# A change to a kernel

A Trainium2 kernel in raw Bass. Each change is traced through the code before it is run; then its result is given, and at the end why.

## The inputs

From the reference program:

~~~python
D_MODEL = 1024
BATCH = 1
SEQ = 256
DEPTH = 2
CTX_LEN = 256
GRID_W = 64
MLA_HEADS = 8
QK_NOPE_DIM = 64
QK_ROPE_DIM = 32
QK_HEAD_DIM = QK_NOPE_DIM + QK_ROPE_DIM
V_HEAD_DIM = 64
Q_LORA_RANK = 256
KV_LORA_RANK = 128
MLA_OUT = MLA_HEADS * V_HEAD_DIM
CONV_DIM = 512
CONV_K = 3
IN_SPLITS = [Q_LORA_RANK,
             Q_LORA_RANK + KV_LORA_RANK,
             Q_LORA_RANK + KV_LORA_RANK + QK_ROPE_DIM,
             Q_LORA_RANK + KV_LORA_RANK + QK_ROPE_DIM + CONV_DIM,
             Q_LORA_RANK + KV_LORA_RANK + QK_ROPE_DIM + 2 * CONV_DIM]
D_IN = Q_LORA_RANK + KV_LORA_RANK + QK_ROPE_DIM + 3 * CONV_DIM
KV_COL_START = Q_LORA_RANK
KV_COL_END = Q_LORA_RANK + KV_LORA_RANK + QK_ROPE_DIM
MIX_WIDTH = MLA_OUT + CONV_DIM
D_FF = 2816
N_MOD = 9
ROPE_BASE = 10000.0
EPS = 1e-6
Q_BLOCK = 128
ATTN_SCALE = 1.0 / math.sqrt(QK_HEAD_DIM)
DEPTH_2 = 1
D_MIX = D_MODEL
ML_HEADS = 4
ML_HEAD_DIM = 128
ML_WIDTH = ML_HEADS * ML_HEAD_DIM
HG_HEADS = 4
CONV_W = 3
def setup_inputs(seed=0):
    out = dict(first_inputs(seed))
    for name, value in second_inputs(seed + 1).items():
        if name != "x":
            out[name + "_2"] = value
    return out
def setup_inputs(seed=0):
    import zlib
    import numpy as np
    out = dict(_drawn_inputs(seed))
    spreads = {}
    factors = {'ctx': 3.245,
     'b_ada': 3.037,
     'q_norm_w': 8.0,
     'kv_norm_w': 8.0,
     'norm1_w_2': 2.976,
     'mlstm_norm_w_2': 14.704,
     'hgrn_lb_logits_2': 8.0,
     'hgrn_norm_w_2': 3.113,
     'norm2_w_2': 6.541}
    for name, (base, spread) in spreads.items():
        noise = np.random.default_rng([zlib.crc32(name.encode()), seed]).standard_normal(out[name].shape)
        drawn = base * np.exp(spread * noise) if base else spread * noise
        out[name] = __import__('jax').numpy.asarray(drawn.astype(out[name].dtype))
    for name, factor in factors.items():
        out[name] = (out[name] * factor).astype(out[name].dtype)
    return out
~~~

## The kernel

This version passes the check below. Parts that the changes do not touch are left out, as marked.

~~~python
from contextlib import ExitStack
import numpy as np
import concourse.bass as bass
from concourse import mybir
F32 = mybir.dt.float32
F32R = mybir.dt.float32r
U32 = mybir.dt.uint32
ACT = mybir.ActivationFunctionType
ALU = mybir.AluOpType
AX_X = mybir.AxisListType.X
P = 128
D = 1024
KC = D // P
CTX, LAT = 256, 256
T = CTX + LAT
FF = 2816
FC = FF // P
DEPTH = 2
N_MOD, N_MOD_2 = 9, 6
HEADS, NOPE, ROPE, VD = 8, 64, 32, 64
# ... lines 21 to 23 left out
GRID = 64
# ... lines 25 to 31 left out
N_SCALED = 3
MH = 4
MSCALE = P ** -0.5
# ... lines 35 to 53 left out
UP = FC
GROUPS = (KC, KC, FC - 2 * KC)
# ... lines 56 to 120 left out
def build_program(nc, stream, sides_in, columns_in, cond_in, x_in, ctx2_in, params_in, consts_in, out, until=None):
    with ExitStack() as stack:
        def sb(name, shape):
            return stack.enter_context(nc.sbuf_tensor(name, shape, F32))
        raw = [sb(f"raw{s}", [P, KC, UNIT]) for s in range(RING)]
        x = sb("x", [P, KC, T])
        squares = sb("squares", [P, 4, T])
# ... lines 128 to 137 left out
        gates = sb("gates", [P, KC, 2])
# ... lines 139 to 141 left out
        scaled, rms = scratch[:, 0:N_SCALED, :], scratch[:, N_SCALED, :]
        column_products = [scratch[:, 2 * c:2 * c + 2, :].rearrange("p a t -> p (a t)") for c in range(2)]
        shift_strip = sb("shift_strip", [P, KC, 36])
        w_hi = stack.enter_context(nc.sbuf_tensor("w_hi", [P, 2, KC, P], F32R))
        w_lo = stack.enter_context(nc.sbuf_tensor("w_lo", [P, 2, KC, P], F32R))
        with ExitStack() as shared:
            h_hi = shared.enter_context(nc.sbuf_tensor("h_hi", [P, KC, T], F32R))
            h_lo = shared.enter_context(nc.sbuf_tensor("h_lo", [P, KC, T], F32R))
            hidden_hi = shared.enter_context(nc.sbuf_tensor("hidden_hi", [P, FC, T], F32R))
            hidden_lo = shared.enter_context(nc.sbuf_tensor("hidden_lo", [P, FC, T], F32R))
        h = sb("h", [P, 2 * KC, T])
        arena = sb("arena", [P, 2 * FC, T])
        bank = [stack.enter_context(nc.psum_tensor(f"bank{b}", [P, 512], F32)) for b in range(8)]
        sems = {}
        def sem(name):
            if name not in sems:
                sems[name] = stack.enter_context(nc.semaphore(name))
            return sems[name]
# ... lines 160 to 176 left out
        unit_begun = sem("unit_begun")
        half_begun = sem("half_begun")
        half_high = sem("half_high")
        half_ready = sem("half_ready")
        loaded = sem("inputs_loaded")
        x_updated = sem("x_updated")
# ... lines 183 to 188 left out
        NORM_AT = {name: n for n, (name, _, _) in enumerate(NORMS)}
        UPDATED = {name: updates for name, updates, _ in NORMS}
        START = {name: t0 for name, _, t0 in NORMS}
        OUT_BANK = (2, 3, 6, 7, 0, 1, 2, 3)
        PAIR_BANKS = ((0, 1), (2, 3), (6, 7))
        ROW_BANK, TURN_BANK = 4, 5
        TURNED_BANK = (6, 7, 0, 1)
# ... lines 196 to 212 left out
        def raw_parts(name, kc=KC):
# ... lines 214 to 216 left out
        THEN = {"norm20": ("in0", 0), "norm30": ("up20", 0), "norm11": ("up11", 0), "norm21": ("in1", 0), "norm31": ("up21", 0)}
        TAIL = FC - KC
        areas = [((lambda kc: h_hi[:, kc, :]), (lambda kc: h_lo[:, kc, :])),
# ... lines 220 to 231 stand in the diff
        def raw_units(name):
            return 0 if name not in DELAYED else FIRST_RAW if name == "norm10" else RAW_UNITS
        BIAS_BANK = 5
# ... lines 235 to 248 left out
        IN_BANK = (0, 1, 2, 3) + (6, 7, 2, 3) * 3
# ... lines 250 to 253 left out
        class Chain:
# ... lines 255 to 262 left out
            def link(self, instruction):
                self.wait(self.mark(instruction))
# ... lines 265 to 324 left out
        HALVES_BEFORE_UP = DEPTH * (2 * (2 * UP + 8 * len(GROUPS)) + 16 + 8) + 1 + len(HALVES_B) + 8
        gate_h = column_slots.rearrange("p s (k t) -> p (s k) t", t=LAT)
        DECAY_STEPS = (16, 17, 18, 19)
        V_HALVES = [n for n, (name, _) in enumerate(HALVES_B) if name.endswith("_v")]
# ... lines 329 to 340 stand in the diff
            return not (isinstance(n, int) and n == 0)
        def spread(j, rows):
            return const("ident", j, 1, rows=rows).broadcast_to([rows, P])
        def lat_valid(direction, c):
# ... lines 345 to 364 left out
        def _(sp):
# ... lines 366 to 369 left out
            for n in range(n_units):
                if n >= RING:
                    sp.wait_ge(unit_begun, n + 2 - RING)
# ... lines 373 to 405 left out
        def _(pe):
            class At:
                half, turned, norms, delayed, biased = 0, 0, 0, 0, 0
            def side_sum(j):
# ... lines 410 to 419 left out
                for kc in range(KC):
                    g = 32 * (kc % 4)
                    last = nc.tensor.matmul(bank[ROW_BANK][g:g + 32, 0:UNIT], cond[:, kc, strip], side_raw[j][:, kc, :],
                                            start=pos == 0 and kc < 4, stop=pos == len(BATCHES[b]) - 1 and kc >= 4,
                                            skip_group_check=True)
# ... lines 425 to 437 left out
            def split_product(acc, half, operand, chunks, first_chunk=0, begins_unit=False, start=True, stop=True):
                pe.wait_ge(half_high, half + 1)
                buffer = At.half % 2
                hi, lo = operand
                for kc in range(chunks):
                    for n, v in enumerate((hi, lo)):
                        last = nc.tensor.matmul(acc, w_hi[:, buffer, kc, :], v(first_chunk + kc), start=start and kc == n == 0,
                                                stop=False)
                        if kc == 0 and n == 0:
                            last.then_inc(half_begun, 1)
                        if kc == 0 and n == 1 and begins_unit:
                            last.then_inc(unit_begun, 1)
                pe.wait_ge(half_ready, half + 1)
# ... lines 451 to 456 stand in the diff
                last = [None, None]
                for step in range(KC + 2):
                    for sub, kc in ((0, step), (1, step - 2)):
                        if not 0 <= kc < KC:
                            continue
                        if kc == 0:
                            pe.wait_ge(half_ready, At.half + sub + 1)
                        if sub == 0:
                            await_chunk("h_high", kc)
                        hi, lo = operands[sub]
                        for n, (w, v) in enumerate(((w_hi, hi), (w_lo, hi), (w_hi, lo))):
                            if sub == 0 and n == 2:
                                await_chunk("h_ready", kc)
                            last[sub] = nc.tensor.matmul(accs[sub], w[:, (At.half + sub) % 2, kc, :], v(kc), start=kc == n == 0,
                                                         stop=kc == KC - 1 and n == 2)
                            if kc == n == 0 and sub < units:
                                last[sub].then_inc(unit_begun, 1)
                            if sub == 1 and step == KC - 1 and n == 0:
                                last[sub].then_inc(half_begun, 1)
                At.half += 2
                return last
            def normed(t0, area=0):
                hi, lo = areas[area]
                return (lambda kc: hi(kc)[:, t0:]), (lambda kc: lo(kc)[:, t0:])
# ... lines 481 to 496 left out
            def first_unit(unit, accs, at):
                hi, lo = normed(0, RAW_AREA["norm10"])
                if unit == FIRST_RAW - 1:
                    pe.wait_ge(sem("scale_moved"), 1)
                for sub in range(2):
                    pe.wait_ge(half_high, At.half + 1)
                    buffer = At.half % 2
# ... lines 504 to 529 left out
            def raw_unit(name, unit, accs, start, marks, at):
                n, t0, k = NORM_AT[name], START[name], DELAYED.index(name)
                hi, lo = normed(start, RAW_AREA[name])
                for sub in range(2):
                    pe.wait_ge(half_high, At.half + 1)
                    buffer = At.half % 2
# ... lines 536 to 580 left out
            def joined_sums(kc):
# ... lines 582 to 585 left out
                for tc in range((T - first) // P):
                    last = nc.tensor.matmul(bank[JOINED_BANK][:, 2 * tc:2 * tc + 2], squares[:, kc % 4, first + tc * P:first + (tc + 1) * P],
                                            sum_weights[:, kc, :], start=kc == tc == 0, stop=kc == KC - 1, skip_group_check=True)
                    if kc == KC - 1 and tc == 0:
                        last.then_inc(half_begun, 1)
                last.then_inc(sem("square_added"), 1)
            def joined_spread(name, to):
                chunks = (T - START[name]) // P
                first = chunks if name == "final1" else 0
                pe.wait_ge(sem("diag_ready"), diags_before("final1") + chunks * (2 if name == "final1" else 1))
# ... lines 596 to 599 left out
            def norm_sum(name):
                n, t0 = NORM_AT[name], START[name]
                pe.wait_ge(sem("side_done"), At.turned)
                for k, part in enumerate((square_sum, squares[:, 2, :], squares[:, 3, :])):
# ... lines 604 to 607 left out
                    for tc in range((T - t0) // P):
                        last = nc.tensor.matmul(bank[SUM_BANK][:, tc:tc + 1], part[:, t0 + tc * P:t0 + (tc + 1) * P], ones[:, 0:1],
                                                start=k == tc == 0, stop=k == 2, skip_group_check=True)
                        if k == tc == 0 and joint(name):
                            last.then_inc(half_begun, 1)
# ... lines 613 to 617 left out
            def swiglu(name, norm, norm_after):
                f, t0 = FFNS.index(name), START[norm]
                operand = normed(t0, OPERAND_AREA[norm])
                def pair(p):
                    j, at = p % PAIRS, AT[f"up{name}", p]
                    pe.wait_ge(sem("pair_moved"), p + (UP * f + 1))
                    full_wait(pe, at)
                    accs = [bank[PAIR_BANKS[j][gv]][:, 0:T - t0] for gv in range(2)]
                    if p < raw_units(norm) and norm == "norm10":
                        first_unit(p, accs, at)
                        return
                    if p < raw_units(norm):
                        raw_unit(norm, p, accs, t0, (None, sem("pair_ready")), at)
                        return
                    if p == raw_units(norm) and norm in DELAYED:
                        await_chunk("h_ready", KC - 1)
                    if p == 0:
# ... lines 635 to 641 stand in the diff
                for p in range(UP):
                    pair(p)
                pe.wait_ge(sem("pair_moved"), UP * f + UP + 1)
                down(name, f"ffn{name}", UP * f, t0, norm_after)
            def down(name, update, hidden_before, t0, norm_after):
                before = KC * BANKED.index(update)
                operand = (lambda kc: hidden_parts(name, kc)[0][:, t0:]), (lambda kc: hidden_parts(name, kc)[1][:, t0:])
                for j in range(4 * len(GROUPS)):
                    at = AT[f"down{name}", j]
                    g, pair_of_chunks = j % len(GROUPS), j // len(GROUPS)
                    full_wait(pe, at)
                    if name == "21" and j == CTX_SUM:
                        pe.wait_ge(sem("ctx_added"), KC - 1)
                        nc.tensor.matmul(bank[SUM_BANK][:, 0:CTX], ones, border_squares[0], start=True, stop=True)\
                            .then_inc(sem("ctx_summed"), 1)
                    pe.wait_ge(sem("hidden_ready"), hidden_before + min(KC * (g + 1), FC) if j < len(GROUPS) else hidden_before + FC)
                    if j == 3 * len(GROUPS):
                        pe.wait_ge(x_updated, before_updates(update) + 2)
                    if norm_after == "final1" and g == 2 and j > len(GROUPS):
                        for kc in (2 * pair_of_chunks - 2, 2 * pair_of_chunks - 1):
# ... lines 662 to 669 stand in the diff
                    joined_sums(KC - 2)
                    joined_sums(KC - 1)
                    At.norms = NORM_AT["norm_a"] + 1
                    joined_spread("norm_a", FACTOR_BANK)
                elif norm_after not in DELAYED:
                    norm_sum(norm_after)
            def out_product(name, update, t0, norm_after, await_chunk=None):
# ... lines 677 to 690 stand in the diff
                tag, t0 = f"mix{i}", CTX if i == DEPTH - 1 else 0
                def await_chunk(part, kc):
                    pe.wait_ge(sem(part), h_before(f"norm2{i}") + kc + 1)
# ... lines 694 to 702 left out
                for n in range(16):
# ... lines 704 to 715 left out
                    if n == 4:
                        await_chunk("h_ready", KC - 1)
# ... lines 718 to 734 left out
                for n, (what, j) in enumerate(HEAD_STEPS):
                    acc = bank[IN_BANK[8 + n % 4]]
# ... lines 737 to 744 left out
                    if what == "value":
                        parts = 2 if j == 0 else 1
                        for q in range(parts):
                            some = slice(q * (T // parts), (q + 1) * (T // parts))
                            last = nc.tensor.matmul(acc[:, some], latent[:, 2, j * P:(j + 1) * P], w_v[:, some], start=True, stop=True,
                                                    skip_group_check=True)
# ... lines 751 to 791 left out
                            pe.wait_ge(sem("attended"), seen(i) // 2 + r - 1)
# ... lines 793 to 804 left out
                pe.wait_ge(sem("attended"), seen(i) // 2 + len(units) // 2)
                pe.wait_ge(sem("conv_out"), 4 * i + 4)
                out_product(f"out{i}", tag, t0, f"norm3{i}")
            def projections():
                def await_chunk(part, kc):
# ... lines 810 to 978 left out
            pe.sem_inc(sem("pair_moved"), 3)
# ... lines 980 to 993 left out
                            lambda part, kc: pe.wait_ge(sem("mixed_b" if part == "h_ready" else "out_high"), kc + 1))
                conv_ffn()
        @block.scalar
        def _(act):
# ... lines 998 to 1028 left out
                        nc.scalar.activation(border_squares[kc], x[:, kc, 0:CTX], ACT.Square).then_inc(sem("ctx_squared"), 1)
# ... lines 1030 to 1032 left out
                        .then_inc(sem("ctx_rms"), 1)
# ... lines 1034 to 1100 left out
            def modulate(name, kc):
                hi = areas[OPERAND_AREA[name]][0]
# ... lines 1103 to 1107 left out
                if kc > 0:
                    act.wait_ge(sem("h_lat_ready"), h_before(name) + kc)
                    own.wait(own.n - (1 if kc < KC and t0 == 0 else 0))
                    nc.scalar.activation(hi(kc - 1)[:, t0:], scaled[:, (kc - 1) % N_SCALED, t0:], ACT.Copy).then_inc(sem("h_high"), 1)
# ... lines 1112 to 1133 left out
            def joined_norm():
                chunks = (T - START["final1"]) // P
# ... lines 1136 to 1140 left out
                nc.scalar.activation(norm_rms[:, 0:chunks], sums[:, 1, :], ACT.Sqrt, bias=eps_squared, scale=1.0 / D).then_inc(sem("rms_ready"), 1)
                act.sem_inc(sem("square_ready"), KC)
                nc.scalar.activation(norm_rms[:, chunks:2 * chunks], sums[:, 0, :], ACT.Sqrt, bias=const("eps"), scale=1.0 / D)\
                    .then_inc(sem("rms_ready"), 1)
                convert(AT["gate", 0], 0)
# ... lines 1146 to 1148 left out
                for kc in range(KC):
                    act.wait_ge(sem("h_lat_ready"), h_before("norm_a") + kc + 1)
                    nc.scalar.activation(h_hi[:, kc, CTX:], gate_h[:, kc, :], ACT.Copy).then_inc(sem("h_high"), 1)
            def swiglu(name, norm_name, norm_after):
# ... lines 1153 to 1158 stand in the diff
                    act.wait_ge(sem("bias_moved"), DELAYED.index(norm_name) + 1)
                    for which, a, b in halves(norm_name):
                        last = nc.scalar.activation(squares[:, p, a:b], squares[:, p, a:b], ACT.Silu, bias=delayed_bias[p][0][which])
                        own.mark(last) if which else None
                    own.wait(own.n)
                    last.then_inc(sem("silu_ready"), 1)
                def high(p, j):
                    act.wait_ge(sem("pair_moved"), p + (UP * f + 4))
                    nc.scalar.activation(hidden_parts(name, p)[0][:, t0:], squares[:, j, t0:], ACT.Copy).then_inc(sem("hidden_high"), 1)
# ... lines 1168 to 1220 left out
            def mla_and_conv(i):
# ... lines 1222 to 1242 left out
                for n, (what, j) in enumerate(HEAD_STEPS):
# ... lines 1244 to 1246 left out
                    acc = bank[IN_BANK[8 + n % 4]]
# ... lines 1248 to 1442 left out
                        act.wait_ge(sem("product_b"), p + 1)
# ... lines 1444 to 1451 left out
                        act.wait_ge(sem("product_b"), p + 2)
                    nc.scalar.activation(gate_bank[p % 2], acc_b[j][0], ACT.Silu).then_inc(sem("gate_b"), 1)
                def high(p, j):
                    act.wait_ge(sem("product_b"), p + 4)
# ... lines 1456 to 1488 left out
        def _(dve):
# ... lines 1490 to 1492 left out
            def convert(at, sub, chunks=KC):
                buffer = At.half % 2
# ... lines 1495 to 1546 left out
            def raw_low(name, kc):
                for k, (which, a, b) in enumerate(halves(name)):
                    hi, lo = (part(kc)[:, a:b] for part in areas[RAW_AREA[name]])
# ... lines 1550 to 1552 left out
            def add_square(name, kc):
# ... lines 1554 to 1556 left out
                nc.vector.tensor_tensor(square_sum[:, t0:], square_sum[:, t0:], squares[:, kc % 4, t0:], ALU.add).then_inc(sem("square_added"), 1)
# ... lines 1558 to 1561 left out
            def operand_step(name, kc):
                t0, before = START[name], h_before(name)
                hi, lo = areas[OPERAND_AREA[name]]
                if kc < KC:
                    if kc >= N_SCALED:
                        dve.wait_ge(sem("h_ready"), before + kc - N_SCALED + 1)
                    nc.vector.tensor_tensor(scaled[:, kc % N_SCALED, t0:], x[:, kc, t0:], norm_scale[:, t0:], ALU.mult)\
                        .then_inc(sem("h_scaled"), 1)
                if 1 <= kc <= KC:
                    dve.wait_ge(sem("h_scaled"), before + kc)
                    s, b = modulation(name, kc - 1, 0)
                    target = scaled[:, (kc - 1) % N_SCALED, CTX:]
                    nc.vector.tensor_scalar(target, target, s, b, ALU.mult, ALU.add).then_inc(sem("h_lat_ready"), 1)
# ... lines 1575 to 1581 stand in the diff
                convert(first, 0)
                for kc in range(KC):
                    raw_low(name, kc)
                convert(first, 1)
# ... lines 1586 to 1622 left out
            def norm(name, then=None):
                n, t0 = NORM_AT[name], START[name]
                chunks = (T - t0) // P
# ... lines 1626 to 1634 left out
                if name.startswith("final"):
                    for kc in range(KC):
                        nc.vector.scalar_tensor_tensor(x[:, kc, t0:], x[:, kc, t0:], param(name, kc, 1), factor,
                                                       ALU.mult, ALU.mult).then_inc(x_updated, 1)
# ... lines 1639 to 1641 left out
                for kc in range(KC + 2):
                    if kc < KC:
                        target = gate_h[:, kc, :]
                        nc.vector.tensor_tensor(target, x[:, kc, t0:], factor, ALU.mult).then_inc(sem("h_scaled"), 1)
                    if 1 <= kc <= KC:
                        dve.wait_ge(sem("h_scaled"), before + kc)
                        s, b = modulation(name, kc - 1, 0)
                        target = gate_h[:, kc - 1, :]
                        nc.vector.tensor_scalar(target, target, s, b, ALU.mult, ALU.add)\
                            .then_inc(sem("h_lat_ready"), 1)
                    if kc >= 2:
# ... lines 1653 to 1655 left out
                        hi, lo = areas[OPERAND_AREA[name]]
                        nc.vector.tensor_tensor(lo(c)[:, t0:], gate_h[:, c, :], hi(c)[:, t0:].bitcast(F32), ALU.subtract)\
                            .then_inc(sem("h_ready"), 1)
            def joined_norm():
                n, chunks = NORM_AT["final1"], (T - START["final1"]) // P
                for part in range(2):
                    some = slice(part * chunks, (part + 1) * chunks)
                    dve.wait_ge(sem("rms_ready"), n + part + 1)
                    nc.vector.reciprocal(norm_rinv[:, some], norm_rms[:, some]).then_inc(sem("diag_ready"), chunks)
# ... lines 1665 to 1667 left out
                before, hi, lo = h_before("norm_a"), *areas[OPERAND_AREA["norm_a"]]
                for kc in range(KC + 2):
                    if kc < KC:
                        nc.vector.tensor_tensor(gate_h[:, kc, :], x[:, kc, CTX:], bank[FACTOR_BANK][:, 0:LAT], ALU.mult).then_inc(sem("h_scaled"), 1)
                    if 1 <= kc <= KC:
                        dve.wait_ge(sem("h_scaled"), before + kc)
                        s, b = modulation("norm_a", kc - 1, 0)
                        nc.vector.tensor_scalar(gate_h[:, kc - 1, :], gate_h[:, kc - 1, :], s, b, ALU.mult, ALU.add).then_inc(sem("h_lat_ready"), 1)
                    if kc >= 2:
                        c = kc - 2
                        dve.wait_ge(sem("h_high"), before + c + 1)
                        nc.vector.tensor_tensor(lo(c)[:, CTX:], gate_h[:, c, :], hi(c)[:, CTX:].bitcast(F32), ALU.subtract).then_inc(sem("h_ready"), 1)
            def final_update(kc):
                dve.wait_ge(sem("rinv_spread"), NORM_AT["norm_a"] + 1)
                nc.vector.scalar_tensor_tensor(x[:, kc, CTX:], x[:, kc, CTX:], param("final1", kc, 1), bank[FINAL_BANK][:, 0:LAT],
                                               ALU.mult, ALU.mult).then_inc(x_updated, 1)
# ... lines 1684 to 1689 stand in the diff
                def delayed_products(p=0):
                    dve.wait_ge(sem("pair_ready"), UP * f + p + 1)
                    nc.vector.tensor_tensor(squares[:, p, t0:], bank[PAIR_BANKS[p][0]][:, 0:T - t0], norm_scale[:, t0:], ALU.mult)\
                        .then_inc(sem("gate_scaled"), 1)
                    own.link(nc.vector.tensor_tensor(squares[:, 3, t0:], bank[PAIR_BANKS[p][1]][:, 0:T - t0], norm_scale[:, t0:], ALU.mult))
                def delayed_product(p=0):
                    dve.wait_ge(sem("bias_moved"), DELAYED.index(norm_name) + 1)
                    dve.wait_ge(sem("silu_ready"), UP * f + p + 1)
                    for which, a, b in halves(norm_name):
                        last = nc.vector.scalar_tensor_tensor(squares[:, p, a:b], squares[:, 3, a:b], delayed_bias[p][1][which],
                                                              squares[:, p, a:b], ALU.add, ALU.mult)
                        own.mark(last) if which else None
                    own.wait(own.n)
# ... lines 1703 to 1710 stand in the diff
                elif norm_name in DELAYED:
                    delayed_norm(norm_name, *(AT[f"up{name}", p] for p in range(3)))
                else:
                    convert(AT[f"up{name}", 1], 0)
                for p in range(1, UP):
# ... lines 1716 to 1729 left out
                    if p + 1 < UP:
                        convert(AT[f"up{name}", p + 1], 0)
                    else:
                        convert(AT[f"down{name}", 0], 0, GROUPS[0])
                    rest(p - 1, (p - 1) % PAIRS)
                    columns(f"up{name}", p)
                last = (UP - 1, (UP - 1) % PAIRS)
                return (lambda: product(*last)), (lambda: rest(*last))
# ... lines 1738 to 1743 stand in the diff
                                                              gates[:, kc, which:which + 1], x[:, kc, start:start + CTX],
                                                              ALU.mult, ALU.add)
                last.then_inc(x_updated, 1)
            def context_norm(n):
                if n == CTX_RINV:
                    factors(2, 0, ("norm_a",))
                    own.link(nc.vector.tensor_tensor(scales[:, :, 0], scales[:, :, 0], param("final1"), ALU.mult))
                    dve.wait_ge(sem("ctx_rms"), 1)
                    own.link(nc.vector.reciprocal(ctx_rinv, ctx_rms))
                if 0 <= n - CTX_SCALED < KC:
                    kc = n - CTX_SCALED
                    nc.vector.tensor_tensor(ctx_h[kc], x[:, kc, 0:CTX], ctx_rinv, ALU.mult).then_inc(sem("ctx_scaled"), 1)
# ... lines 1756 to 1811 left out
            def mla_and_conv(i):
                tag, t0 = f"mix{i}", CTX if i == DEPTH - 1 else 0
                def delayed_latents(u=0):
                    dve.wait_ge(sem("latent_sum"), 4 * i + 2 * u + 2)
                    for sub in range(2):
                        c, first = 2 * u + sub, t0 if u == 0 else 0
                        target = latent[:, c, :] if c < 3 else q_heads[:, HEADS, :]
# ... lines 1819 to 1847 left out
                def rope_products(j):
                    acc = bank[IN_BANK[8 + j % 4]][:, CTX - t0:T - t0]
# ... lines 1850 to 1884 left out
                for n in range(len(units) + 5):
# ... lines 1886 to 1898 left out
                    if 0 <= m < len(units) and m % 2:
                        hd, tc, _ = units[m]
                        dve.wait_ge(sem("attend_sum"), seen(i) // 2 + m // 2 + 1)
                        numerator, inverse = (bank[m // 2 % 2][:, k * P:(k + 1) * P] for k in range(2))
                        spread_, out_ = (attended_parts[:, m // 2 % 2, k, :] for k in range(2))
                        own.link(nc.vector.tensor_copy(spread_, inverse))
# ... lines 1905 to 1916 stand in the diff
                nc.vector.tensor_tensor(small[:, 56:64].rearrange("p (d c) -> p d c", d=2), logits[:, :, 0, :], logits[:, :, 1, :],
                                        ALU.subtract).then_inc(sem("bound_logits"), 1)
            def segments(a, backwards):
                v = a.rearrange("p (s t) -> p s t", s=2)
                return v[:, :, ::-1] if backwards else v
            def gate_rows(part):
                g, log_f, forward, backward = squares[:, 3, :], gate_tmp[0], gate_tmp[1], gate_tmp[2]
                sums = [forward[0:MH, :], backward[0:MH, :]]
                u_back = arena[0:MH, 43, :]
# ... lines 1926 to 1956 left out
            def qk_conv(group, c):
# ... lines 1958 to 1960 left out
                for source, target, rows, cols in windows:
                    source, target = (a.rearrange("p (r c) -> p r c", c=cols) for a in (source, target))
# ... lines 1963 to 2019 left out
            def hgrn():
# ... lines 2021 to 2028 left out
                def update(what, level):
# ... lines 2030 to 2033 left out
                    for d in range(2):
                        target, half = (hg_queries[d], 1 - d) if what == "query" else (hg_keys[d], d)
# ... lines 2036 to 2066 left out
            def mlstm():
# ... lines 2068 to 2127 left out
                def gated(part, hd):
                    if part == "hg":
                        out_, gate, weight, turned = hg_out, g_gate, "hg_norm", bank[6 + hd // 2][:, hd % 2 * LAT:(hd % 2 + 1) * LAT]
                        dve.wait_ge(sem("hg_turned"), hd // 2 * 2 + 2)
                        dve.wait_ge(sem("hg_gate_moved"), hd + 1)
                    else:
                        out_, gate, weight, turned = ml_out, o_gate, "ml_norm", bank[TURNED_BANK[hd]][:, 0:LAT]
                        dve.wait_ge(sem("ml_turned"), hd + 1)
                    nc.vector.scalar_tensor_tensor(out_[:, hd, :], turned, param(weight, hd, 1), gate[:, hd, :], ALU.mult, ALU.mult)                        .then_inc(sem(f"{part}_gated"), 1)
# ... lines 2137 to 2157 left out
                    gated("ml", hd)
                    if hd:
                        out_rest(MH + hd - 1)
                out_rest(2 * MH - 1)
# ... lines 2162 to 2168 stand in the diff
                    dve.wait_ge(sem("up_moved"), p + 1)
                    for tap, (ro, co), (ri, ci) in taps(ROWS, GRID):
                        for part in range(2):
                            source = bank[PAIR_BANKS[j][part]][:, 0:LAT].rearrange("p (r c) -> p r c", c=GRID)
                            acc = acc_b[j][part].rearrange("p (r c) -> p r c", c=GRID)
                            w = param("ffn_conv", tap * 2 * FC + part * FC + p, 1)
                            if k >= 2:
                                dve.wait_ge(sem("tap"), p * N_TAPS + (k - 1))
                            nc.vector.scalar_tensor_tensor(acc[:, ro, co], source[:, ri, ci], w, acc[:, ro, co], ALU.mult, ALU.add)\
                                .then_inc(sem("tap"), 1)
                            k += 1
                def product(p, j):
                    dve.wait_ge(sem("tap"), p * N_TAPS + N_TAPS)
                    dve.wait_ge(sem("gate_b"), p + 1)
                    dve.wait_ge(sem("hidden_ready"), p + (UP * len(FFNS) - 2))
                    nc.vector.tensor_tensor(product_b[j], gate_bank[p % 2], acc_b[j][1], ALU.mult).then_inc(sem("product_b"), 1)
# ... lines 2185 to 2191 stand in the diff
                convolve(1, 1)
                product(0, 0)
                for p in range(UP - 2):
                    if p == UP - 3:
                        At.half += 2 * UP
                        dve.wait_ge(half_ready, At.half)
# ... lines 2198 to 2267 left out
                        pool.wait_ge(sem("ctx_squared"), kc + 1)
# ... lines 2269 to 2287 left out
    def put(name, value, rows=P):
# ... lines 2289 to 2314 left out
    def put(name, value, first_row=0):
# ... lines 2316 to 2321 left out
    axis, half = ROPE // 2, ROPE // 4
# ... lines 2323 to 2331 left out
        low = d % axis < half
# ... lines 2333 to 2417 left out
~~~

## The check

Each version is built for the chip and then run in the instruction-level simulator with its race detector on. The run must end, and the outputs must be finite and agree with the reference within bounds. A version can fail by a data race, a semaphore race, a deadlock, NaN or inf, wrong values, a read of memory that it has not written, or a refusal by the build. The simulator fills memory that was never written with NaN and refuses most reads of bytes that still belong to an earlier tile.

## Change 1, to the kernel above

~~~diff
--- before.py
+++ after.py
@@ -220,12 +220,23 @@
                  ((lambda kc: hidden_hi[:, TAIL + kc, :]), (lambda kc: hidden_lo[:, TAIL + kc, :]))]
         OPERAND_AREA = {"norm10": 1, "norm20": 0, "norm30": 0, "norm11": 1, "norm21": 0, "norm31": 0, "norm_a": 0, "norm_b": 0}
         RAW_AREA = {"norm10": 0, "norm20": 1, "norm30": 1, "norm11": 0, "norm21": 1, "norm31": 1}
+        PAIRED_FFNS, PAIRED_UPDATES = ("21", ""), ("mix1", "ffn21", "mix_b", "ffn_b")
+        beside = (lambda kc: h_hi[:, kc, CTX:]), (lambda kc: h_hi[:, kc, 0:CTX])
         SPILLS = {"10": True, "20": False, "11": True, "21": False, "": False}
         def hidden_parts(name, p):
             if SPILLS[name] and p >= TAIL:
                 return h_hi[:, p - TAIL, :], h_lo[:, p - TAIL, :]
             return hidden_hi[:, p, :], hidden_lo[:, p, :]
+        def hidden_low(name, p, t0):
+            if name in PAIRED_FFNS:
+                return hidden_hi[:, p, 0:CTX]
+            return hidden_parts(name, p)[1][:, t0:]
+        def low(name, kc, t0):
+            if name == "norm31":
+                return h_hi[:, kc, 0:CTX]
+            return areas[OPERAND_AREA[name]][1](kc)[:, t0:]
         RAW_UNITS, FIRST_RAW = 2, 3
+        value_parts = [squares[:, 3, 0:CTX], squares[:, 3, CTX:]]
         unit_bias = small[:, 84:84 + 4 * FIRST_RAW].rearrange("p (s c) -> p s c", s=2)
         delayed_bias = [[[unit_bias[:, sub, 2 * u + which:2 * u + which + 1] for which in range(2)] for sub in range(2)]
                         for u in range(FIRST_RAW)]
@@ -329,12 +340,12 @@
         WIDE = ("ml_k", "hg_zf", "hg_zb", "ml_v", "hg_v")
         HG_STAGES = ["diagonal"] + list(range(LEVELS + 1))
         N_TAPS = 2 * 8
-        acc_b = [[arena[:, 6 + 2 * e + part, 0:LAT] for part in range(2)] for e in range(3)]
-        product_b = [arena[:, 12 + e, 0:LAT] for e in range(3)]
+        acc_b = [[arena[:, FC + 6 + 2 * e + part, 0:LAT] for part in range(2)] for e in range(3)]
+        product_b = [arena[:, FC + 12 + e, 0:LAT] for e in range(3)]
         gate_bank = [bank[4 + e][:, 0:LAT] for e in range(2)]
-        border_squares = [arena[:, kc, 0:CTX] for kc in range(KC)]
-        ctx_h = [arena[:, KC + kc, 0:CTX] for kc in range(KC)]
-        ctx_rms, ctx_rinv, rms_row = arena[:, 2 * KC, 0:CTX], arena[:, 2 * KC + 1, 0:CTX], arena[0:1, 2 * KC + 2, 0:CTX]
+        border_squares = [arena[:, FC + kc, 0:CTX] for kc in range(KC)]
+        ctx_h = [arena[:, FC + KC + kc, 0:CTX] for kc in range(KC)]
+        ctx_rms, ctx_rinv, rms_row = arena[:, FC + 2 * KC, 0:CTX], arena[:, FC + 2 * KC + 1, 0:CTX], arena[0:1, FC + 2 * KC + 2, 0:CTX]
         CTX_SQUARES, CTX_RMS, CTX_RINV, CTX_SCALED, CTX_HIGH, CTX_LOW = 1, 11, 12, 13, 15, 16
         CTX_SUM = 5
         def later(n):
@@ -451,6 +462,22 @@
                 for kc in range(chunks):
                     last = nc.tensor.matmul(acc, w_lo[:, buffer, kc, :], hi(first_chunk + kc), start=False,
                                             stop=stop and kc == chunks - 1)
+                At.half += 1
+                return last
+            def paired_product(acc, half, both, chunks, first_chunk=0, begins_unit=False, start=True, stop=True):
+                pe.wait_ge(half_high, half + 1)
+                buffer = At.half % 2
+                for kc in range(chunks):
+                    last = nc.tensor.matmul(acc[:, :], w_hi[:, buffer, kc, :], both(first_chunk + kc), start=start and kc == 0,
+                                            stop=False, skip_group_check=True)
+                    if kc == 0:
+                        last.then_inc(half_begun, 1)
+                    if kc == 1 and begins_unit:
+                        last.then_inc(unit_begun, 1)
+                pe.wait_ge(half_ready, half + 1)
+                for kc in range(chunks):
+                    last = nc.tensor.matmul(acc[:, CTX:], w_lo[:, buffer, kc, :], both(first_chunk + kc)[:, CTX:], start=False,
+                                            stop=stop and kc == chunks - 1, skip_group_check=True)
                 At.half += 1
                 return last
             def joint_product(accs, operands, await_chunk, units=1):
@@ -635,7 +662,10 @@
                         _, last = joint_product(accs, [operand] * 2, await_chunk)
                     else:
                         for gv in range(2):
-                            last = split_product(accs[gv], At.half, operand, KC, begins_unit=gv == 0)
+                            if t0:
+                                last = paired_product(bank[PAIR_BANKS[j][gv]], At.half, lambda kc: h_hi[:, kc, :], KC, begins_unit=gv == 0)
+                            else:
+                                last = split_product(accs[gv], At.half, operand, KC, begins_unit=gv == 0)
                     last.then_inc(sem("pair_ready"), 1)
                 def await_chunk(part, kc):
                     pe.wait_ge(sem(part), h_before(norm) + kc + 1)
@@ -662,8 +692,12 @@
                             joined_sums(kc)
                     for sub in range(2):
                         c = 2 * pair_of_chunks + sub
-                        last = split_product(bank[OUT_BANK[c]][:, 0:T - t0], At.half, operand, GROUPS[g], KC * g, sub == 0,
-                                             g == 0, g == len(GROUPS) - 1)
+                        if name in PAIRED_FFNS:
+                            last = paired_product(bank[OUT_BANK[c]], At.half, lambda kc: hidden_hi[:, kc, :], GROUPS[g], KC * g, sub == 0,
+                                                  g == 0, g == len(GROUPS) - 1)
+                        else:
+                            last = split_product(bank[OUT_BANK[c]][:, 0:T - t0], At.half, operand, GROUPS[g], KC * g, sub == 0,
+                                                 g == 0, g == len(GROUPS) - 1)
                         if g == len(GROUPS) - 1:
                             last.then_inc(sem("acc_ready"), 1)
                 if norm_after == "final1":
@@ -677,14 +711,18 @@
                 for j in range(4):
                     full_wait(pe, AT[name, j])
                     if j == 0 and await_chunk:
-                        for last in joint_product([bank[OUT_BANK[sub]][:, 0:T - t0] for sub in range(2)], [normed(t0)] * 2, await_chunk):
+                        for last in joint_product([bank[OUT_BANK[sub]][:, CTX:] for sub in range(2)], [beside] * 2, await_chunk):
                             last.then_inc(sem("acc_ready"), 1)
                         continue
                     if j == 3:
                         pe.wait_ge(x_updated, before_updates(update) + 2)
                     for sub in range(2):
-                        split_product(bank[OUT_BANK[2 * j + sub]][:, 0:T - t0], At.half, normed(t0), KC, 0, sub == 0)\
-                            .then_inc(sem("acc_ready"), 1)
+                        acc = bank[OUT_BANK[2 * j + sub]]
+                        if t0:
+                            last = paired_product(acc, At.half, lambda kc: h_hi[:, kc, :], KC, 0, sub == 0)
+                        else:
+                            last = split_product(acc[:, :], At.half, normed(t0), KC, 0, sub == 0)
+                        last.then_inc(sem("acc_ready"), 1)
                 if norm_after not in DELAYED:
                     norm_sum(norm_after)
             def mla_and_conv(i):
@@ -1153,6 +1191,12 @@
                 f, t0 = FFNS.index(name), START[norm_name]
                 def silu(p, j):
                     act.wait_ge(sem("pair_ready"), p + (UP * f + 1))
+                    if t0:
+                        for part, target in enumerate((squares[:, j, 0:t0], value_parts[p % 2])):
+                            nc.scalar.activation(target, bank[PAIR_BANKS[j][part]][:, 0:t0], ACT.Copy).then_inc(sem("part_copied"), 1)
+                        act.wait_ge(sem("parts_joined"), p - RAW_UNITS + 1)
+                        nc.scalar.activation(squares[:, j, t0:], squares[:, j, t0:], ACT.Silu).then_inc(sem("silu_ready"), 1)
+                        return
                     nc.scalar.activation(squares[:, j, t0:], bank[PAIR_BANKS[j][0]][:, 0:T - t0], ACT.Silu).then_inc(sem("silu_ready"), 1)
                 def delayed_silu(p=0):
                     act.wait_ge(sem("gate_scaled"), sum(raw_units(other) for other in DELAYED_FFN[:DELAYED_FFN.index(norm_name)]) + p + 1)
@@ -1575,7 +1619,7 @@
                 if kc >= 2:
                     c = kc - 2
                     dve.wait_ge(sem("h_high"), before + c + 1)
-                    nc.vector.tensor_tensor(lo(c)[:, t0:], scaled[:, c % N_SCALED, t0:], hi(c)[:, t0:].bitcast(F32), ALU.subtract)\
+                    nc.vector.tensor_tensor(low(name, c, t0), scaled[:, c % N_SCALED, t0:], hi(c)[:, t0:].bitcast(F32), ALU.subtract)\
                         .then_inc(sem("h_ready"), 1)
             def first_norm(first, second, third, fourth, scale_unit, finish_unit):
                 name = "norm10"
@@ -1684,6 +1728,16 @@
             def swiglu(name, norm_name):
                 f, t0 = FFNS.index(name), START[norm_name]
                 def product(p, j):
+                    if t0:
+                        gate, value = (bank[b][:, t0:] for b in PAIR_BANKS[j])
+                        dve.wait_ge(sem("part_copied"), 2 * (p - RAW_UNITS) + 1)
+                        nc.vector.tensor_tensor(squares[:, j, t0:], gate, squares[:, j, 0:t0], ALU.add).then_inc(sem("parts_joined"), 1)
+                        dve.wait_ge(sem("part_copied"), 2 * (p - RAW_UNITS) + 2)
+                        own.link(nc.vector.tensor_tensor(value_parts[p % 2], value, value_parts[p % 2], ALU.add))
+                        dve.wait_ge(sem("silu_ready"), p + (UP * f + 1))
+                        nc.vector.tensor_tensor(squares[:, j, t0:], squares[:, j, t0:], value_parts[p % 2], ALU.mult)\
+                            .then_inc(sem("pair_moved"), 1)
+                        return
                     dve.wait_ge(sem("silu_ready"), p + (UP * f + 1))
                     nc.vector.tensor_tensor(squares[:, j, t0:], squares[:, j, t0:], bank[PAIR_BANKS[j][1]][:, 0:T - t0], ALU.mult)\
                         .then_inc(sem("pair_moved"), 1)
@@ -1703,8 +1757,8 @@
                     last.then_inc(sem("pair_moved"), 1)
                 def rest(p, j):
                     dve.wait_ge(sem("hidden_high"), p + (UP * f + 1))
-                    hi, lo = hidden_parts(name, p)
-                    nc.vector.tensor_tensor(lo[:, t0:], squares[:, j, t0:], hi[:, t0:].bitcast(F32), ALU.subtract)\
+                    hi = hidden_parts(name, p)[0]
+                    nc.vector.tensor_tensor(hidden_low(name, p, t0), squares[:, j, t0:], hi[:, t0:].bitcast(F32), ALU.subtract)\
                         .then_inc(sem("hidden_ready"), 1)
                 if norm_name == "norm10":
                     first_norm(*(AT[f"up{name}", p] for p in range(4)), delayed_products, delayed_product)
@@ -1738,6 +1792,15 @@
             def update_chunk(name, kc, t0):
                 dve.wait_ge(sem("acc_ready"), KC * BANKED.index(name) + kc + 1)
                 acc = bank[OUT_BANK[kc]]
+                if name in PAIRED_UPDATES:
+                    tokens = x[:, kc, CTX:]
+                    for part in range(2) if name != "mix_b" or kc >= 2 else (1,):
+                        last = nc.vector.scalar_tensor_tensor(tokens, acc[:, part * CTX:(part + 1) * CTX], gates[:, kc, 0:1], tokens,
+                                                              ALU.mult, ALU.add)
+                        if part == 0:
+                            own.link(last)
+                    last.then_inc(x_updated, 1)
+                    return
                 for start, which in ((0, 1), (CTX, 0)):
                     if start >= t0:
                         last = nc.vector.scalar_tensor_tensor(x[:, kc, start:start + CTX], acc[:, start - t0:start - t0 + CTX],
@@ -1905,12 +1968,13 @@
                         own.link(nc.vector.tensor_tensor(out_, numerator, spread_, ALU.mult))
                         high = h_hi[:, hd // 2, tc * P:(tc + 1) * P]
                         own.link(nc.vector.tensor_copy(high, out_))
-                        nc.vector.tensor_tensor(h_lo[:, hd // 2, tc * P:(tc + 1) * P], out_, high.bitcast(F32),
-                                                ALU.subtract).then_inc(sem("attended"), 1)
+                        rest = h_hi[:, hd // 2, tc * P - CTX:(tc + 1) * P - CTX] if t0 else h_lo[:, hd // 2, tc * P:(tc + 1) * P]
+                        nc.vector.tensor_tensor(rest, out_, high.bitcast(F32), ALU.subtract).then_inc(sem("attended"), 1)
                     if n in CONV_STEPS[i]:
                         c = CONV_STEPS[i].index(n)
                         dve.wait_ge(sem("conv_high"), 4 * i + c + 1)
-                        nc.vector.tensor_tensor(h_lo[:, 4 + c, t0:], squares[:, c, t0:], h_hi[:, 4 + c, t0:].bitcast(F32), ALU.subtract)\
+                        rest = h_hi[:, 4 + c, 0:CTX] if t0 else h_lo[:, 4 + c, :]
+                        nc.vector.tensor_tensor(rest, squares[:, c, t0:], h_hi[:, 4 + c, t0:].bitcast(F32), ALU.subtract)\
                             .then_inc(sem("conv_out"), 1)
             def bounds_of_decay():
                 logits = param("lb").rearrange("p (d l c) -> p d l c", d=2, l=2)
@@ -2162,7 +2226,7 @@
             def out_rest(j):
                 source = hg_out[:, j, :] if j < MH else ml_out[:, j - MH, :]
                 dve.wait_ge(sem("out_high"), j + 1)
-                nc.vector.tensor_tensor(h_lo[:, j, CTX:], source, h_hi[:, j, CTX:].bitcast(F32), ALU.subtract).then_inc(sem("mixed_b"), 1)
+                nc.vector.tensor_tensor(h_hi[:, j, 0:CTX], source, h_hi[:, j, CTX:].bitcast(F32), ALU.subtract).then_inc(sem("mixed_b"), 1)
             def conv_ffn():
                 def convolve(p, j):
                     k = 0
@@ -2185,7 +2249,7 @@
                 def rest(p, j):
                     dve.wait_ge(sem("product_b"), p + 4)
                     dve.wait_ge(sem("hidden_high"), p + (UP * len(FFNS) + 1))
-                    nc.vector.tensor_tensor(hidden_lo[:, p, CTX:], product_b[j], hidden_hi[:, p, CTX:].bitcast(F32), ALU.subtract)\
+                    nc.vector.tensor_tensor(hidden_hi[:, p, 0:CTX], product_b[j], hidden_hi[:, p, CTX:].bitcast(F32), ALU.subtract)\
                         .then_inc(sem("hidden_ready"), 1)
                 dve.sem_inc(sem("product_b"), 3)
                 convolve(0, 0)
~~~

### Trace

1. Hunks, in order.
- Helpers: `PAIRED_FFNS`, `PAIRED_UPDATES`, `beside`, `hidden_low`, `low`, `value_parts` (two halves of `squares[:, 3]`).
- `acc_b`, `product_b`, `border_squares`, `ctx_h`, `ctx_rms`, `ctx_rinv`, `rms_row` move up by FC=22 arena slots.
- New `paired_product`: a full 512-column pass of `w_hi`, then a 256-column pass of `w_lo` into `acc[:, CTX:]`.
- PE `swiglu`, `down` and `out_product` call it; the joint product of mix_b uses `beside`.
- ACT `silu` gains two copies, `part_copied`, and a wait on `parts_joined`.
- DVE: `operand_step` low target, `product`, `rest`, `update_chunk`, attention and conv remainders, `out_rest`, conv `rest`.

2. Arithmetic. Is the split product still complete? Columns 0:256 of the operand hold the low part and 256:512 the high part. The first pass gives `acc[:, 0:256] = w_hi*lo` and `acc[:, 256:512] = w_hi*hi`; the second adds `w_lo*hi` to the upper half. The sum of the halves is the old three-term product. `start=start and kc == 0` is on a 512-column matmul, so every column is overwritten once, and the `w_lo` pass with `start=False` adds. In `down`, start is only at g=0 and the groups of 8, 8, 6 chunks accumulate. The lower half receives no stop flag; by the Trainium skill's PSUM page `last_mm` has no observable effect on hardware, and `skip_group_check=True` is given. One bank, 512 fp32, legal.

3. Semaphore counts in `paired_product`. One `half_begun` at kc=0 and one `unit_begun` at kc=1 when `begins_unit`, the same number as `split_product`; chunks are 8 or 6, so kc=1 exists. The stored `last` carries the caller's increment. Counts agree.

4. Operand for up21. `low("norm31", c, CTX)` is `h_hi[:, c, 0:CTX]`, 256 columns against 256 of `scaled[..., t0:]`. PE pairs p=0,1 are raw units from area 1, unchanged. At p=2, `await_chunk("h_ready", KC - 1)` precedes the first `paired_product`, so all eight lows are written. Who last read those bytes? The mix1 output product; its accumulators feed the x updates that norm31 needs, and the low also follows `h_high`. Ordered.

5. Mix1 remainders. High goes to `h_hi[:, hd//2, tc*P:]`; with tc=2,3 the rest goes to 0:128 and 128:256. Could the context columns of `h_hi` still be read then? In layer 0 the same loop writes these columns as high values, and the layer's projections read whole rows before attention. PE waits `attended` and `conv_out >= 4*i + 4` before `out_product`. Rows 0..3 and 4..7 are all covered.

6. ACT and DVE in up21, p=2: j=2, banks 6,7. ACT copies `bank[6][:, 0:256]` to `squares[:, 2, 0:256]` (`part_copied`=1), then bank 7 to `squares[:, 3, 0:256]` (=2), then waits `parts_joined >= 1`. DVE waits 1, adds bank 6 upper to it, increments; waits 2, adds bank 7. DVE touches bank 6 only after ACT left it, while ACT is in bank 7: no collision. The Silu then reads SBUF. Middle trip p=10: waits 17, 18 and 9, matching eight earlier pairs. Last p=21: 39, 40, 20. Each tensor_tensor has at most one PSUM input.

7. Reuse of `value_parts`. ACT at p=3 writes `squares[:, 3, CTX:]`, which `delayed_product(1)` reads. Is that ordered? Before silu(3), silu(2) waited on `parts_joined >= 1`, issued by DVE after the product of p=1; DVE is strict FIFO, so that increment covers this product. For p=4 the wait in silu(3) comes after DVE's multiply of p=2. So two slots are enough whatever PE's lead.

8. Bank reuse: PE pair 5 waits `pair_moved` at UP*f+6, which is product(2) (count p+4). ACT's copies precede that product through `part_copied`. `down` waits UP*f+23, product(19), whose banks are 2,3, the first output banks; the others follow `hidden_ready` for all FC.

9. Can the new ACT wait close a cycle? silu(p) now needs DVE to reach product(p), which on DVE follows `rest(p - 1, ...)` and so ACT's high(p-1). If ACT issued silu(p) before high(p-1), both would stall. The ACT loop stands in lines 1168 to 1220, left out. The DVE order (product, convert, rest) fits high(p-1) ahead of silu(p), but this stays open.

10. Arena aliasing. `h` has 16 slots and `arena` 44, following the closed `shared` stack, so arena 0..21 lies over `hidden_hi` and 22..43 over `hidden_lo`. The low halves for "21" occupy `hidden_hi[:, p, 0:CTX]`, where `border_squares` used to be; these now lie in hidden_lo 0..18, columns 0:CTX. norm31's raw lows use hidden_lo 14..21, columns CTX: only. No overlap. The conv accumulators move to slots 28..36, clear of the lows that conv `rest` writes; `hidden_lo` is no longer read by down "". Mixer users of 28..36 are left out, but the first accumulator write needs the up product, after norm_b.

11. Context operand. `ctx_h` leads to high and low parts, the high presumably in context columns of `h_hi`. Could that destroy norm31's lows? `ctx_scaled` depends on `ctx_rms`, that on the sum matmul at j=5 of down "21", which is after every up21 matmul; matmuls complete in order. Safe.

12. Mix_b. `out_rest` writes `h_hi[:, j, 0:CTX]`, read by `beside` after `mixed_b`. j=0 accumulates three terms into `acc[:, CTX:]`, and `update_chunk` uses part 1 only for kc<2, both parts for kc>=2. Projections read the context columns earlier; whether mixer scratch sits there is in left-out lines. No printed line shows it.

13. `update_chunk`: part 0 is linked before part 1 reads `tokens` again; one `x_updated` per chunk as before. Gate index 0 is the latent one. mix0, ffn10, ffn20, ffn11 keep the old path, and `acc[:, :]` equals 0:T there.

14. Weighing. No fault follows from the printed lines. The riskiest new access is ACT's copy into `squares[:, 3, CTX:]` at p=3, closed by silu(2)'s `act.wait_ge(sem("parts_joined"), p - RAW_UNITS + 1)`. The remaining risk is the hidden ACT order of step 9 and scratch in `h_hi`'s context columns. The forecast is a pass.

Verdict before the run: it passes the check (chance of passing: 77 in 100).

### Result

The version passed the check. It also gave the right result on a Trainium2 chip.

## Why change 1 passed

A near version failed with a data race:

~~~text
RaceCondition: Single-core race (core 0)
WRITE(arena) without proper synchronization with prior op READ(hidden_hi) which is PE instruction #7292, but this WRITE is only synchronized with PE instructions through #7291.
Prior Instruction I-9407 :  PE Matmult out=[dt.float32@bank3_set:[[512, 128], [1, 512]]] in=[dt.float32r@hidden_hi_set+512:[[11264, 128], [1, 512]], dt.float32r@w_hi_set+1152:[[2048, 128], [1, 128]]] start_tensor_calc=False stop_tensor_calc=False tile_size=(128, 128) tile_position=(0, 0) 
[cut]
~~~

From that version to this one:

~~~diff
--- before.py
+++ after.py
@@ -341,10 +341,10 @@
         HG_STAGES = ["diagonal"] + list(range(LEVELS + 1))
         N_TAPS = 2 * 8
-        acc_b = [[arena[:, 6 + 2 * e + part, 0:LAT] for part in range(2)] for e in range(3)]
-        product_b = [arena[:, 12 + e, 0:LAT] for e in range(3)]
+        acc_b = [[arena[:, FC + 6 + 2 * e + part, 0:LAT] for part in range(2)] for e in range(3)]
+        product_b = [arena[:, FC + 12 + e, 0:LAT] for e in range(3)]
         gate_bank = [bank[4 + e][:, 0:LAT] for e in range(2)]
-        border_squares = [arena[:, kc, 0:CTX] for kc in range(KC)]
-        ctx_h = [arena[:, KC + kc, 0:CTX] for kc in range(KC)]
-        ctx_rms, ctx_rinv, rms_row = arena[:, 2 * KC, 0:CTX], arena[:, 2 * KC + 1, 0:CTX], arena[0:1, 2 * KC + 2, 0:CTX]
+        border_squares = [arena[:, FC + kc, 0:CTX] for kc in range(KC)]
+        ctx_h = [arena[:, FC + KC + kc, 0:CTX] for kc in range(KC)]
+        ctx_rms, ctx_rinv, rms_row = arena[:, FC + 2 * KC, 0:CTX], arena[:, FC + 2 * KC + 1, 0:CTX], arena[0:1, FC + 2 * KC + 2, 0:CTX]
         CTX_SQUARES, CTX_RMS, CTX_RINV, CTX_SCALED, CTX_HIGH, CTX_LOW = 1, 11, 12, 13, 15, 16
         CTX_SUM = 5
~~~

`h` and `arena` reuse the space of the closed `shared` buffers: 16 slots over `h_hi` and `h_lo`, then `arena` 0..21 over `hidden_hi` and 22..43 over `hidden_lo`. The base kernel could put `border_squares` at `arena[:, kc, 0:CTX]`, because down "21" read only columns `t0:`. Now `hidden_low` stores the low parts in `hidden_hi[:, p, 0:CTX]` and `paired_product` reads whole rows.

The near version kept the old slots. Its message shows a matmul reading 512 columns at `hidden_hi_set+512`, which is chunk 1, with `w_hi_set+1152` (buffer 1, chunk 1), into `bank3`. The arena write was ordered only through #7291, one PE instruction earlier. That is likely the kc=0 matmul carrying `half_begun`, and the writer likely the Square into `border_squares`; the message does not name the writer.

`arena[:, FC + kc, 0:CTX]` moves these scratch tiles to 22..40, over `hidden_lo` 0..18, which the paired down products no longer read. The raw lows at `hidden_lo` 14..21 appear to use only `CTX:`. Accumulators and products of the conv move to 28..36, away from lows written to `hidden_hi[:, p, 0:CTX]`.

The rule, from message and code: a later write to aliased bytes must be ordered after the last matmul that reads them.

The trace in hindsight. The forecast was right. Step 10 decided it: it saw that the low halves now lie "where `border_squares` used to be" and checked the moved slots. Step 14 nevertheless named the `value_parts` copy as the riskiest access, while the near version broke at the arena alias. Recounted: waits 17, 18 and 9 at p=10; 39, 40 and 20 at p=21; product(19) on banks 2,3. Step 9 left the ACT order open, steps 10 and 12 left mixer scratch open, and step 11 guessed with "presumably". The pass settles these for the checker's run; the reported chip run gave the right result. Step 10's "columns CTX: only" also rests on `halves`, which is left out.

To carry over. When a change widens a matmul operand into columns that were idle, list every scratch tile aliased onto those bytes and check that its last use is ordered before the operand is written there, or its writes after the last matmul reading them, or that the tile has moved to bytes no longer read.
